# A change to a kernel

A Trainium2 kernel in raw Bass. Each change is traced through the code before it is run; then its result is given, and at the end why.

## The inputs

From the reference program:

~~~python
D_MODEL = 1024
BATCH = 1
SEQ = 512
DEPTH = 2
HEAD_DIM = 64
A_HEADS = 8
A_KV_HEADS = 2
B_HEADS = 8
B_KV_HEADS = 2
IDX_HEADS = 8
IDX_DIM = 64
WINDOW = 128
BLOCK = 128
TOPK_MAX = 256
ROPE_THETA = 10000.0
D_FF = ((-(-8 * D_MODEL // 3)) + 255) // 256 * 256
ALPHA = (2.0 * DEPTH) ** 0.25
BETA = (8.0 * DEPTH) ** -0.25
A_Q = A_HEADS * HEAD_DIM
A_KV = A_KV_HEADS * HEAD_DIM
B_Q = B_HEADS * HEAD_DIM
B_KV = B_KV_HEADS * HEAD_DIM
I_Q = IDX_HEADS * IDX_DIM
I_K = IDX_DIM
I_W = IDX_HEADS
_PIECES = [A_Q, A_KV, A_KV, B_Q, B_KV, B_KV, I_Q, I_K]
SPLITS = [int(v) for v in np.cumsum(_PIECES)]
D_IN = SPLITS[-1] + I_W
kernel_name = "hybrid_swa_sink_dsa_deepnorm_adaln"
_drawn_inputs = setup_inputs
def setup_inputs(seed: int = 0) -> dict:
    key = jax.random.key(seed)
    ks = jax.random.split(key, 20)
    f32 = jnp.float32
    nrm = lambda k, shape, s: jax.random.normal(k, shape, f32) * s
    x = nrm(ks[0], (BATCH, SEQ, D_MODEL), 1.0)
    c = nrm(ks[1], (BATCH, D_MODEL), 1.0)
    offset = jax.random.randint(ks[2], (BATCH, 1), 0, 1024, dtype=jnp.int32)
    positions = offset + jnp.arange(SEQ, dtype=jnp.int32)[None, :]
    w_ada = nrm(ks[3], (DEPTH, D_MODEL, 6 * D_MODEL), 0.5 * D_MODEL ** -0.5)
    b_ada = nrm(ks[4], (DEPTH, 6 * D_MODEL), 0.01)
    col_scale = np.ones((D_IN,), np.float32)
    col_scale[SPLITS[1]:SPLITS[2]] = BETA
    col_scale[SPLITS[4]:SPLITS[5]] = BETA
    w_in = nrm(ks[5], (DEPTH, D_MODEL, D_IN), D_MODEL ** -0.5) * jnp.asarray(col_scale)
    attn_sinks = nrm(ks[6], (DEPTH, A_HEADS), 1.0)
    g_a = 1.0 + nrm(ks[7], (DEPTH, A_Q), 0.02)
    g_b = 1.0 + nrm(ks[8], (DEPTH, B_Q), 0.02)
    w_o = nrm(ks[9], (DEPTH, A_Q + B_Q, D_MODEL), BETA * (A_Q + B_Q) ** -0.5)
    ln1_g = 1.0 + nrm(ks[10], (DEPTH, D_MODEL), 0.02)
    ln1_b = nrm(ks[11], (DEPTH, D_MODEL), 0.02)
    w_gate = nrm(ks[12], (DEPTH, D_MODEL, D_FF), D_MODEL ** -0.5)
    w_up = nrm(ks[13], (DEPTH, D_MODEL, D_FF), D_MODEL ** -0.5)
    w_down = nrm(ks[14], (DEPTH, D_FF, D_MODEL), BETA * D_FF ** -0.5)
    ln2_g = 1.0 + nrm(ks[15], (DEPTH, D_MODEL), 0.02)
    ln2_b = nrm(ks[16], (DEPTH, D_MODEL), 0.02)
    return {"x": x, "c": c, "positions": positions, "w_ada": w_ada, "b_ada": b_ada,
            "w_in": w_in, "attn_sinks": attn_sinks, "g_a": g_a, "g_b": g_b, "w_o": w_o,
            "ln1_g": ln1_g, "ln1_b": ln1_b, "w_gate": w_gate, "w_up": w_up, "w_down": w_down,
            "ln2_g": ln2_g, "ln2_b": ln2_b}
def setup_inputs(seed=0):
    import zlib
    import numpy as np
    out = dict(_drawn_inputs(seed))
    spreads = {}
    factors = {'attn_sinks': 4.013, 'g_a': 6.032, 'g_b': 5.72}
    for name, (base, spread) in spreads.items():
        noise = np.random.default_rng([zlib.crc32(name.encode()), seed]).standard_normal(out[name].shape)
        drawn = base * np.exp(spread * noise) if base else spread * noise
        out[name] = __import__('jax').numpy.asarray(drawn.astype(out[name].dtype))
    for name, factor in factors.items():
        out[name] = (out[name] * factor).astype(out[name].dtype)
    return out
~~~

## The kernel

This version passes the check below. Parts that the changes do not touch are left out, as marked.

~~~python
from contextlib import ExitStack
import numpy as np
import concourse.bass as bass
from concourse import mybir
F32 = mybir.dt.float32
F32R = mybir.dt.float32r
I32 = mybir.dt.int32
ALU = mybir.AluOpType
ACT = mybir.ActivationFunctionType
P = 128
D_MODEL, SEQ, DEPTH = 1024, 512, 2
HD = 64
# ... lines 13 to 20 left out
T = SEQ // P
KD = D_MODEL // P
# ... lines 23 to 25 left out
PW = 1024
# ... lines 27 to 31 left out
GU_P = (WO_P + 8, WO_P + 8 + 2 * FG[0] + FG[0])
DN_P = (GU_P[0] + 2 * FG[0], GU_P[1] + 2 * FG[1])
NP = DN_P[1] + FG[1]
RING = 4
assert NP % RING == 0 and NP == 92 and D_MODEL == 1024 and SEQ == 512
PHASES = [(C0P[c], CP[c]) for c in range(5)] + [(WO_P, 4), (WO_P + 4, 4)]
# ... lines 38 to 41 left out
GU_BANK = (4, 0)
UNITS = [("A", t) for t in range(T)] + [("B", 0), ("B", 1), ("B", 3), ("B", 2)]
IDX_TILES = (3, 2, 1)
# ... lines 45 to 69 left out
ROUND_TILES = {i: [t for t in IDX_TILES if i in ROUNDS_AT[t]] for i in range(64)}
MASKS_AT = {36: (1,), 41: (3,), 54: (2,)}
SH1, SC1, SH2, SC2, GT1, GT2 = range(6)
ADA_ORDER = ((0, SH1), (0, SC1), (0, SH2), (0, SC2), (0, GT1), (1, SH1), (1, SC1), (1, SH2), (1, SC2),
             (0, GT2), (1, GT1), (1, GT2))
# ... lines 75 to 81 stand in the diff
def keys_of(unit):
    kind, t = unit
    lo = max(t - 1, 0) * P if kind == "A" else 0
    return lo, (t + 1) * P
def build_trunk(nc, x, c_col, positions, inv_freq, weights, w_ada, b_ada, b_gate, ln_col, ln_row, sinks, g_col, out):
    with ExitStack() as ctx:
        def sb(name, shape, dt=F32, on=ctx):
            return on.enter_context(nc.sbuf_tensor(name, shape, dt))
        def sem(name):
            return ctx.enter_context(nc.semaphore(name))
        bank = [ctx.enter_context(nc.psum_tensor(f"bank{i}", [P, 512], F32)) for i in range(8)]
        w_raw = sb("w_raw", [P, RING, PW])
        w_hi = sb("w_hi", [P, RING, PW], F32R)
        w_lo = sb("w_lo", [P, RING, PW], F32R)
        xs = sb("xs", [P, T, D_MODEL])
        hT_hi = sb("hT_hi", [P, KD, SEQ], F32R)
        hT_lo = sb("hT_lo", [P, KD, SEQ], F32R)
        scratch = sb("scratch", [P, PW])
        ada_w = sb("ada_w", [P, RING, PW])
        ada_acc = sb("ada_acc", [P, 2, PW])
# ... lines 102 to 105 left out
        ones = sb("ones", [P, P])
# ... lines 107 to 110 left out
        modb = sb("modb", [P, 6 * DEPTH, KD])
        mod = sb("mod", [P, 6 * DEPTH, KD])
# ... lines 113 to 142 left out
        angles = pq[:, 1, 0:2]
        queries = qT[:].rearrange("p a b s -> p (a b s)")
        keys = kT[:].rearrange("p a b s -> p (a b s)")
        first_ada = [ada_w[:, n, :] for n in range(RING)]
        first_ada += [queries[:, n * PW:(n + 1) * PW] for n in range(4)]
        first_ada += [keys[:, n * PW:(n + 1) * PW] for n in range(2)]
        first_ada += [pT[:, 2 * n:2 * n + 2, :].rearrange("p a s -> p (a s)") for n in range(2)]
        first_ada += [pq[:, 0, 2 * n:2 * n + 2, :].rearrange("p a s -> p (a s)") for n in range(2)]
        first_ada += [pk[:].rearrange("p t n -> p (t n)"), g_row[:]]
# ... lines 152 to 169 left out
        hi_ready = sem("hi_ready")
        lo_ready = sem("lo_ready")
        piece_used = sem("piece_used")
        tile_done = sem("tile_done")
        x_transposed = sem("x_transposed")
        coef_ready = sem("coef_ready")
        h_scaled_dve = sem("h_scaled_dve")
# ... lines 177 to 217 left out
        ada_half = sem("ada_half")
        ada_scaled = sem("ada_scaled")
        ada_summed = sem("ada_summed")
        mod_taken = sem("mod_taken")
        mod_reduced = sem("mod_reduced")
        gate_in = [sem("gate_in0"), sem("gate_in1")]
        gt_spread = sem("gt_spread")
        gt_taken = sem("gt_taken")
# ... lines 226 to 231 stand in the diff
            return l * NP + p + 1
        def used(l, p):
            return RING + l * NP + p + 1
        def gained(p):
            l, j = p // NP, (p % NP - WO_P) % 4
# ... lines 237 to 240 left out
        def place(q, t):
            return WO0_ORDER.index(t) if q == WO0 else t
        def wait_phase(eng, l, q, t):
            if place(q, t) < T - 1:
                eng.wait_ge(tile_done, l * 33 + 3 * q + place(q, t) + 1)
# ... lines 246 to 251 stand in the diff
        def h_part(stage, t):
            return gt_row if stage == 0 and t % 2 else scratch
        def parts_free(eng, stage, t):
            back = 2 if stage == 0 else 1
            if stage > 0 or t >= back:
# ... lines 257 to 301 left out
        def rotate(engine, c, t, src=None):
# ... lines 303 to 308 left out
            engine.tensor_tensor(halves[1], halves[0][:, :, ::-1, :], halves[2], ALU.mult)
            return engine.tensor_tensor(a, v, over_heads(cos_t), ALU.mult)
        def rotate_sum(engine, c, t):
            _, (v, a, b) = rope_views(c, t)
            return engine.tensor_tensor(v, a, b, ALU.add)
        block = ctx.enter_context(nc.Block())
        @block.sync
        def _(sp):
            for n in range(2 * KD):
                sp.dma_start(first_ada[n], w_ada[n // KD, n % KD]).then_inc(ada_first_in[n], 16)
# ... lines 319 to 330 left out
            with sp.Fori(1, DEPTH * NP // RING) as i:
                for s in range(RING):
                    sp.wait_ge(lo_ready, i * RING + (s - RING + 1))
# ... lines 334 to 340 left out
        @block.gpsimd
        def _(pool):
# ... lines 343 to 365 left out
            def gain(l, j):
                p = l * NP + WO_P + j
                pool.wait_ge(raw_in[p % RING], 16 * (p // RING + 1))
                for cols, g in gained(p):
                    m = nc.gpsimd.tensor_scalar(w_raw[:, p % RING, cols], w_raw[:, p % RING, cols], g, None, ALU.mult)
                m.then_inc(weight_gained, 1)
            def gained_low_half(l, j):
                p = l * NP + WO_P + j
                pool.wait_ge(weight_gained, 8 * l + j + 1)
                pool.wait_ge(hi_ready, p + 1)
                nc.gpsimd.tensor_tensor(w_lo[:, p % RING, :], w_raw[:, p % RING, :],
                                        w_hi[:, p % RING, :].bitcast(F32), ALU.subtract).then_inc(lo_ready, 1)
            def affine(stage, t):
                pool.wait_ge(row_in, 32 * stage)
                pool.wait_ge(x_transposed, at_tile(stage, t))
                for half in range(2):
                    cols = slice(half * HALF, (half + 1) * HALF)
                    m = nc.gpsimd.tensor_tensor(xs[:, t, cols], xs[:, t, cols], g_row[:, cols], ALU.mult)
                m.then_inc(affine_scaled, 1)
                pool.wait_ge(affine_scaled, t + 1)
                for half in range(2):
                    cols = slice(half * HALF, (half + 1) * HALF)
                    m = nc.gpsimd.tensor_tensor(xs[:, t, cols], xs[:, t, cols], b_row[:, cols], ALU.add)
# ... lines 389 to 397 left out
            nc.gpsimd.memset(ones[:], 1.0).then_inc(consts, 1)
# ... lines 399 to 406 left out
            for g in range(2):
                first, total = SUM_FIRST[g][:2]
                for i, n in enumerate(SUM_FIRST[g][1:]):
# ... lines 410 to 412 left out
                    nc.gpsimd.tensor_tensor(first_ada[total], first_ada[total], first_ada[n if i else first], ALU.add)\
# ... lines 414 to 466 left out
        @block.tensor
        def _(pe):
            nc.tensor.sem_inc(piece_used, RING)
            def wait_piece(l, p):
                pe.wait_ge(hi_ready, converted(l, p))
                pe.wait_ge(lo_ready, converted(l, p))
            def split_product(dst, a_hi, a_lo, b_hi, b_lo, first, last):
# ... lines 474 to 480 stand in the diff
                else:
                    pe.wait_ge(xhat_ready, at_tile(stage - 1, t))
# ... lines 483 to 511 stand in the diff
                    pe.matmul(bank[7][:, 0:2 * P], ident[:], band[:], start=True, stop=True)
            def spread_gate(l, which, b):
                g = ADA_ORDER.index((l, (GT1, GT2)[which]))
                pe.wait_ge(ada_used, (g + 1) * KD)
                for half in range(2):
                    m = pe.matmul(bank[b + half][:], ones[:], ada_acc[:, acc_of(g), half * 512:(half + 1) * 512],
                                  start=True, stop=True)
                m.then_inc(gt_spread, 1)
            def accumulate(l, q, j0, j1, a_hi, a_lo, nk, width, wait_tile, wait_rows=None):
                p0, n = PHASES[q]
                for j in range(j0, j1):
                    wait_piece(l, p0 + j)
                    if wait_rows:
                        wait_rows(j)
                    s = slot(l, p0 + j)
                    for t in range(T):
# ... lines 528 to 530 left out
                        for kk in range(nk):
                            k = j * nk + kk
                            cols = slice(kk * width, (kk + 1) * width)
                            m = split_product(bank[BANKS[q] + t][:, 0:width], a_hi[:, k, rows], a_lo[:, k, rows],
                                              w_hi[:, s, cols], w_lo[:, s, cols],
# ... lines 536 to 540 left out
            def finish_tile(l, q, t, a_hi, a_lo, wait_tile):
                p0, n = PHASES[q]
# ... lines 543 to 545 left out
                for j in range(n - 4, n):
                    if t == 0:
                        wait_piece(l, p0 + j)
                    s = slot(l, p0 + j)
                    for kk in range(2):
                        k = 2 * j + kk
                        cols = slice(kk * 512, (kk + 1) * 512)
                        m = split_product(bank[BANKS[q] + t][:], a_hi[:, k, rows], a_lo[:, k, rows],
                                          w_hi[:, s, cols], w_lo[:, s, cols], k == 0, k == 2 * n - 1)
# ... lines 555 to 558 left out
            def project_first(l):
                p0, n = PHASES[0]
                def block(t, j):
                    s = slot(l, p0 + j)
                    if t == 0:
                        wait_piece(l, p0 + j)
                    if j == 0:
                        pe.wait_ge(h_lo, at_tile(2 * l, t))
                        if l > 0:
                            pe.wait_ge(z_done, at_z(l - 1, DN11, t))
                    rows = slice(t * P, (t + 1) * P)
                    for kk in range(CK[0]):
                        k = j * CK[0] + kk
                        cols = slice(kk * CW[0], (kk + 1) * CW[0])
                        m = split_product(bank[BANKS[0] + t][:], hT_hi[:, k, rows], hT_lo[:, k, rows],
                                          w_hi[:, s, cols], w_lo[:, s, cols], k == 0, k == KD - 1)
                    if t == T - 1:
                        m.then_inc(piece_used, 1)
                    elif j == n - 1:
                        m.then_inc(tile_done, 1)
                def first_blocks():
                    def products(j, rows_part, cols_part, first=False):
                        s = slot(0, p0 + j)
                        for kk in range(CK[0]):
                            k = j * CK[0] + kk
                            pe.matmul(bank[BANKS[0]][:], rows_part[:, k, 0:P],
                                      cols_part[:, s, kk * CW[0]:(kk + 1) * CW[0]], start=first and kk == 0,
                                      stop=False)
                    pe.wait_ge(h_hi, at_tile(0, 0))
                    for j in range(2):
                        pe.wait_ge(hi_ready, converted(0, p0 + j))
                        products(j, hT_hi, w_hi, j == 0)
                    pe.wait_ge(lo_ready, converted(0, p0))
                    products(0, hT_hi, w_lo)
                    pe.wait_ge(h_lo, at_tile(0, 0))
                    for j in range(2):
# ... lines 595 to 605 stand in the diff
                        for t in range(2):
                            block(t, n - 1)
                        continue
                    for j in range(n):
                        for t in (2 * pair, 2 * pair + 1):
                            block(t, j)
                        if pair == 0 and j == 1:
                            transpose_x(2 * l, T - 1, 4)
            def project(l, c, j0, j1):
# ... lines 615 to 623 left out
                accumulate(l, c, j0, j1, hT_hi, hT_lo, CK[c], CW[c], wait_tile)
            def finish_queries(l, t):
                p0, n = PHASES[2]
                rows = slice(t * P, (t + 1) * P)
                for j in range(2, n):
                    if t == 0:
                        wait_piece(l, p0 + j)
                    s = slot(l, p0 + j)
                    for kk in range(CK[2]):
                        k = j * CK[2] + kk
                        cols = slice(kk * CW[2], (kk + 1) * CW[2])
                        m = split_product(bank[BANKS[2] + t][:], hT_hi[:, k, rows], hT_lo[:, k, rows],
                                          w_hi[:, s, cols], w_lo[:, s, cols], False, k == KD - 1)
# ... lines 637 to 640 left out
            def project_keys(l, j, tiles):
                p = PHASES[3][0] + j
                s = slot(l, p)
                for t in tiles:
# ... lines 645 to 649 left out
                    for kk in range(CK[3]):
                        k = j * CK[3] + kk
                        cols = slice(kk * CW[3], (kk + 1) * CW[3])
                        m = split_product(bank[BANKS[3] + t][:, 0:CW[3]], hT_hi[:, k, rows], hT_lo[:, k, rows],
                                          w_hi[:, s, cols], w_lo[:, s, cols], k == 0, k == KD - 1)
# ... lines 655 to 658 left out
            def wait_bank2(l, before):
# ... lines 660 to 665 left out
                else:
                    pe.wait_ge(proj_evac, at_evac(l, 3, T - 1))
                    if l == 0:
                        pe.wait_ge(mod_taken, 3)
# ... lines 670 to 757 left out
            def project_qb(l, t, j):
# ... lines 759 to 765 left out
                for kk in range(CK[4]):
                    k = j * CK[4] + kk
                    cols = slice(kk * CW[4], (kk + 1) * CW[4])
                    m = split_product(bank[QB_BANK][:], hT_hi[:, k, rows], hT_lo[:, k, rows],
                                      w_hi[:, s, cols], w_lo[:, s, cols], k == 0, k == KD - 1)
# ... lines 771 to 774 left out
            def out_first(l, t):
                p0, n = PHASES[WO0]
# ... lines 777 to 782 left out
                for j in range(n):
                    if t == WO0_ORDER[0]:
                        wait_piece(l, p0 + j)
                    s = slot(l, p0 + j)
                    for kk in range(2):
                        k = 2 * j + kk
                        cols = slice(kk * 512, (kk + 1) * 512)
                        m = split_product(bank[t][:], hT_hi[:, k, rows], hT_lo[:, k, rows],
                                          w_hi[:, s, cols], w_lo[:, s, cols], k == 0, k == KD - 1)
# ... lines 792 to 817 left out
            def gate_up(l, g):
                s0 = slot(l, GU_P[g])
                b0 = GU_BANK[g]
                def wait_turn(j, i):
                    pe.wait_ge(hi_ready, i * 4 + converted(l, GU_P[g] + j))
                    pe.wait_ge(lo_ready, i * 4 + converted(l, GU_P[g] + j))
                    pe.wait_ge(gate_read if j % 2 == 0 else gu_ready, i * 2 + (gu_before(l, g) + j // 2 + 1))
                def product(j, cols):
                    s = (s0 + j) % RING
                    for k in range(KD):
                        w = slice(k * P, (k + 1) * P)
                        m = split_product(bank[b0 + j][:, cols], w_hi[:, s, w], w_lo[:, s, w],
                                          hT_hi[:, k, cols], hT_lo[:, k, cols], k == 0, k == KD - 1)
                    return m
                def reduce_ada(i):
                    pe.wait_ge(ada_used, i * KD + 5 * KD)
                    for k in range(KD):
                        m = pe.matmul(bank[3][:, k:k + 1], ada_acc[:, 1, k * P:(k + 1) * P], ones[:, 0:1],
# ... lines 836 to 859 left out
            def down(l, g, half):
# ... lines 861 to 865 left out
                def wait_tile(t):
# ... lines 867 to 870 left out
                    elif q == DN00 and t == T - 1:
                        pe.wait_ge(mod_taken, ADA_COLUMNS)
# ... lines 873 to 886 left out
                accumulate(l, q, 0, PHASES[q][1] - 4, gu_hi, gu_lo, 2, 512, wait_tile)
                for t in range(T):
                    finish_tile(l, q, t, gu_hi, gu_lo, wait_tile)
                    if l + 1 < DEPTH and t > 0:
                        transpose_x(2 * l + 2, t - 1, 4)
# ... lines 892 to 904 stand in the diff
                project(l, 1, 0, 4)
                project(l, 2, 0, 1)
                for t in range(T):
                    transpose_q(l, 0, t)
# ... lines 909 to 930 left out
                def wait_wo1(t):
# ... lines 932 to 936 left out
                    if l == 0 and t == 3:
                        pe.wait_ge(mod_taken, 4)
# ... lines 939 to 945 left out
                for t in range(T):
                    finish_tile(l, WO1, t, hT_hi, hT_lo, wait_wo1)
# ... lines 948 to 955 left out
        @block.scalar
        def _(act):
            conv = [0]
            def convert(l, upto):
                while conv[0] < min(l * NP + upto, DEPTH * NP):
                    p = conv[0]
                    if WO_P <= p % NP < WO_P + 8:
                        act.wait_ge(weight_gained, 8 * l + p % NP - WO_P + 1)
                    else:
                        act.wait_ge(raw_in[p % RING], 16 * (p // RING + 1))
                    act.wait_ge(piece_used, p + 1)
                    nc.scalar.activation(w_hi[:, p % RING, :], w_raw[:, p % RING, :], ACT.Copy).then_inc(hi_ready, 1)
                    conv[0] += 1
            def build_h(stage, t, b0, upto):
                act.wait_ge(coef_ready, stage + 1)
                act.wait_ge(x_transposed, at_tile(stage, t))
                parts_free(act, stage, t)
                if t == 0 and stage % 2 == 1:
                    act.wait_ge(yT_lo, at_unit(stage // 2, 7))
                    act.wait_ge(gt_taken, 2 * (stage // 2) + 1)
                elif t == 0 and stage > 0:
                    act.wait_ge(gt_taken, stage)
                for k in range(dve_chunks(stage, t), KD):
                    m = nc.scalar.activation(h_part(stage, t)[:, k * P:(k + 1) * P],
                                             bank[b0 + 2 * (t % 2) + k // 4][:, (k % 4) * P:(k % 4 + 1) * P],
                                             ACT.Identity, scale=hcoef[:, stage, 0, k:k + 1],
                                             bias=hcoef[:, stage, 1, k:k + 1])
                m.then_inc(h_scaled_act, 1)
                convert(stage // 2, upto)
                act.wait_ge(h_scaled_act, at_tile(stage, t))
                act.wait_ge(h_scaled_dve, scaled_dve(stage, t))
                nc.scalar.activation(hT_hi[:, :, t * P:(t + 1) * P],
                                     h_part(stage, t)[:].rearrange("p (k s) -> p k s", k=KD), ACT.Copy)\
                    .then_inc(h_hi, 1)
# ... lines 990 to 1028 left out
            def relu(l, i, h):
                act.wait_ge(idx_scored, 24 * l + 8 * i + h + 1)
                part = index_bank(h)[:, 0:(IDX_TILES[i] + 1) * P]
                nc.scalar.activation(part, part, ACT.Relu).then_inc(relu_done, 1)
# ... lines 1033 to 1059 left out
            def split_y(l, u):
# ... lines 1061 to 1063 left out
                nc.scalar.activation(hT_hi[:, k0:k0 + 4, t * P:(t + 1) * P],
                                     bank[2][:].rearrange("p (k s) -> p k s", k=4), ACT.Copy).then_inc(yT_hi, 1)
            def attention(l):
                for i in range(64 + LAG_SPLIT):
# ... lines 1068 to 1078 left out
                    for lag, part in ((LAG_NORM, square_y), (LAG_SCALE, scale_y), (LAG_SPLIT, split_y)):
                        if (i - lag) % 8 == 7 and i > lag:
                            part(l, (i - lag) // 8)
# ... lines 1082 to 1085 left out
            def feed(l, g):
                p0 = GU_P[g]
                f0 = gu_before(l, g)
                s0 = slot(l, p0)
                with act.Fori(0, FG[g] // 2) as i:
                    for f in range(2):
                        act.wait_ge(piece_used, i * 4 + used(l, p0 + 2 * f))
                        nc.scalar.activation(silu_g[:, f, :], bank[GU_BANK[g] + 2 * f][:], ACT.Silu)\
                            .then_inc(gate_read, 1)
                        for j in (2 * f + 4, 2 * f + 5):
                            s = (s0 + j) % RING
                            act.wait_ge(raw_in[s], i * 16 + 16 * ((l * NP + p0 + j) // RING + 1))
                            act.wait_ge(piece_used, i * 4 + (l * NP + p0 + j + 1))
                            nc.scalar.activation(w_hi[:, s, :], w_raw[:, s, :], ACT.Copy).then_inc(hi_ready, 1)
# ... lines 1100 to 1104 left out
            act.dma_start(angles[:, 0, 0:32], inv_freq.to_broadcast([P, 32])).then_inc(pos_in, 16)
            act.dma_start(angles[:, 0, 32:36].bitcast(I32), positions).then_inc(pos_in, 16)
            for dst, src in ((modb[:], b_ada), (lnc[:], ln_col), (gcol[:], g_col)):
# ... lines 1108 to 1110 left out
            nc.scalar.activation(cc[:, 1, :], cc[:, 0, :], ACT.Silu).then_inc(rope_table, 1)
            nc.scalar.sem_inc(gate_read, 2)
            act.wait_ge(rope_table, 1)
            for n in SUM_FIRST[0] + SUM_FIRST[1]:
                act.wait_ge(ada_first_in[n], 16)
# ... lines 1116 to 1125 stand in the diff
                        convert(l, C0P[2] + 2)
                    for t in range(T):
                        if (l, c) != (0, 0):
                            evacuate(l, c, t)
                        if c == 0 and t == 1:
# ... lines 1131 to 1154 left out
                for t in range(2):
                    build_h(2 * l + 1, t, 0, 0)
                convert(l, GU_P[0] + 3)
                for t in range(2, T):
                    build_h(2 * l + 1, t, 0, GU_P[0] + 4)
# ... lines 1160 to 1166 left out
                if l + 1 < DEPTH:
                    for t in range(2):
                        build_h(2 * l + 2, t, 4, 0)
                    convert(l + 1, 3)
                    for t in range(2, T):
                        build_h(2 * l + 2, t, 4, 4)
        @block.vector
        def _(dve):
# ... lines 1175 to 1177 left out
            def step(ins):
                steps[0] += 1
                ins.then_inc(dve_step, 1)
                dve.wait_ge(dve_step, steps[0])
            def convert(l, upto):
                while conv[0] < min(l * NP + upto, DEPTH * NP):
                    p = conv[0]
                    dve.wait_ge(hi_ready, p + 1)
                    if WO_P + 4 <= p % NP < WO_P + 8:
                        dve.wait_ge(weight_gained, 8 * l + p % NP - WO_P + 1)
                        dve.wait_ge(lo_ready, p)
                    nc.vector.tensor_tensor(w_lo[:, p % RING, :], w_raw[:, p % RING, :],
                                            w_hi[:, p % RING, :].bitcast(F32), ALU.subtract).then_inc(lo_ready, 1)
                    conv[0] += 1
# ... lines 1192 to 1197 left out
            def first_vector(g):
                for i, n in enumerate(VECTOR_FIRST[g]):
# ... lines 1200 to 1203 left out
                    for half in range(2):
                        cols = slice(half * HALF, (half + 1) * HALF)
                        done = 8 * g + 2 * i + half
                        out = ada_acc[:, g, cols] if n == VECTOR_FIRST[g][-1] else bank[half][:]
                        c = cc[:, 1, n % KD:n % KD + 1]
                        if i == 0:
                            if g > 0:
                                dve.wait_ge(ada_half, 8)
                            m = nc.vector.tensor_scalar(out, first_ada[n][:, cols], c, None, ALU.mult)
                        else:
                            dve.wait_ge(ada_half, done - 1)
                            m = nc.vector.scalar_tensor_tensor(out=out, in0=first_ada[n][:, cols], scalar=c,
                                                               in1=bank[half][:], op0=ALU.mult, op1=ALU.add)
                        m.then_inc(ada_half, 1)
            def ada_piece(n, k, g):
                dve.wait_ge(ada_in[n % RING], 16 * ((n - 2 * KD) // RING + 1))
                acc = ada_acc[:, acc_of(g), :]
                if k == 0:
# ... lines 1222 to 1224 left out
                        dve.wait_ge(mod_reduced, min(g - 1, ADA_COLUMNS))
                    nc.vector.tensor_scalar(acc, ada_w[:, n % RING, :], cc[:, 1, 0:1], None, ALU.mult)\
                        .then_inc(ada_used, 1)
                else:
                    nc.vector.scalar_tensor_tensor(out=acc, in0=ada_w[:, n % RING, :], scalar=cc[:, 1, k:k + 1],
# ... lines 1230 to 1238 stand in the diff
                sh = mod[:, ADA_ORDER.index((l, (SH1, SH2)[second])), :]
                sc = mod[:, ADA_ORDER.index((l, (SC1, SC2)[second])), :]
                nc.vector.scalar_tensor_tensor(out=hcoef[:, stage, 0, :], in0=sc, scalar=1.0,
                                               in1=lnc[:, stage, 0, :], op0=ALU.add, op1=ALU.mult)
                step(nc.vector.scalar_tensor_tensor(out=hcoef[:, stage, 1, :], in0=sc, scalar=1.0,
                                                    in1=lnc[:, stage, 1, :], op0=ALU.add, op1=ALU.mult))
                nc.vector.tensor_tensor(hcoef[:, stage, 1, :], hcoef[:, stage, 1, :], sh, ALU.add)\
                    .then_inc(coef_ready, 1)
                dve.wait_ge(coef_ready, stage + 1)
            def take_gate(l, which, b):
                dve.wait_ge(gate_in[which], 16 * (l + 1))
                dve.wait_ge(gt_spread, 2 * l + which + 1)
                for half in range(2):
                    cols = slice(half * HALF, (half + 1) * HALF)
                    m = nc.vector.scalar_tensor_tensor(out=gt_row[:, cols], in0=bank[b + half][:], scalar=1.0,
                                                       in1=scratch[:, cols], op0=ALU.add, op1=ALU.add)
                m.then_inc(gt_taken, 1)
                dve.wait_ge(gt_taken, 2 * l + which + 1)
            def scale_h(stage, t, b0):
                dve.wait_ge(x_transposed, at_tile(stage, t))
# ... lines 1259 to 1265 stand in the diff
            def split_h(stage, t):
                dve.wait_ge(h_hi, at_tile(stage, t))
                cols = slice(t * P, (t + 1) * P)
                nc.vector.tensor_tensor(hT_lo[:, :, cols], h_part(stage, t)[:].rearrange("p (k s) -> p k s", k=KD),
                                        hT_hi[:, :, cols].bitcast(F32), ALU.subtract).then_inc(h_lo, 1)
            def rope(l, c, t):
# ... lines 1272 to 1274 left out
                step(rotate(nc.vector, c, t))
# ... lines 1276 to 1286 left out
            def add_index_head(l, i, h):
# ... lines 1288 to 1291 left out
                part = index_bank(h)[:, 0:w]
                sc = scores[:, SC_AT[t]:SC_AT[t] + w]
                weight = wi[:, t, h:h + 1]
                if h == 0:
                    nc.vector.tensor_scalar(sc, part, weight, None, ALU.mult).then_inc(idx_acc, 1)
                else:
                    nc.vector.scalar_tensor_tensor(out=sc, in0=part, scalar=weight, in1=sc, op0=ALU.mult, op1=ALU.add)\
                        .then_inc(idx_acc, 1)
                dve.wait_ge(idx_acc, n + 1)
                if h == HEADS - 1:
                    own = scores[:, SC_AT[t] + t * P:SC_AT[t] + w]
                    step(nc.vector.tensor_tensor(own, own, band[:, P:2 * P], ALU.add))
# ... lines 1304 to 1323 left out
            def top_mask(t):
                sc = scores[:, SC_AT[t]:SC_AT[t] + (t + 1) * P]
                dve.wait_ge(dve_step, top_step[t])
                step(nc.vector.tensor_scalar(sc, sc, CUT, NEG, ALU.is_gt, ALU.mult))
            def mask_scores(l, u, h):
# ... lines 1329 to 1344 left out
                nc.vector.tensor_tensor_reduce(out=prob[:, n % P_RING, 0:hi - lo], in0=s_bank(n)[:, 0:hi - lo],
                                               in1=mask, scale=-(HD ** -0.5), scalar=start, op0=ALU.add,
# ... lines 1347 to 1357 left out
            def norm_y(l, u):
# ... lines 1359 to 1362 left out
                if kind == "A":
                    dve.wait_ge(sink_exp, 4 * l + u + 1)
                    step(nc.vector.tensor_tensor(es[:, b, :], rowsum[:, b, :], es[:, b, :], ALU.add))
                    total = es[:, b, :]
                step(nc.vector.reciprocal(recip[:, b, :], total))
# ... lines 1368 to 1370 left out
                nc.vector.tensor_tensor(y[:, b, :].rearrange("p (h d) -> p h d", h=HEADS),
                                        bank[b][:].rearrange("p (h d) -> p h d", h=HEADS),
                                        recip[:, b, :].unsqueeze(2).to_broadcast([P, HEADS, HD]), ALU.mult)\
                    .then_inc(y_normed, 1)
            def ask_root(l, u):
                n = rs_index(l, u)
                dve.wait_ge(y_squared, at_unit(l, u))
                nc.vector.tensor_scalar(rs_in[:, n:n + 1], mean_sq[:, u % 2, :], RMS_EPS, None, ALU.add)\
                    .then_inc(rs_asked, 1)
            def split_y(l, u):
# ... lines 1381 to 1384 left out
                nc.vector.tensor_tensor(hT_lo[:, k0:k0 + 4, cols], bank[2][:].rearrange("p (k s) -> p k s", k=4),
                                        hT_hi[:, k0:k0 + 4, cols].bitcast(F32), ALU.subtract).then_inc(yT_lo, 1)
            def residual(l, q, t, first):
# ... lines 1388 to 1392 left out
                nc.vector.tensor_tensor(ztmp[:], bank[BANKS[q] + t][:], gt_row[:, cols], ALU.mult)\
                    .then_inc(z_done, 1)
                dve.wait_ge(z_done, at_z(l, q, place(q, t)))
                step(nc.vector.scalar_tensor_tensor(out=xs[:, t, cols], in0=xs[:, t, cols],
                                                    scalar=ALPHA if first else 1.0, in1=ztmp[:],
                                                    op0=ALU.mult, op1=ALU.add))
# ... lines 1399 to 1401 left out
            def moments(l, second, t):
                r = rs_index(l, 8 + 4 * second + t)
                dve.wait_ge(dve_step, steps[0])
                step(nc.vector.bn_aggr(mean_var[:, t, :], stats[:, t, :, :]))
                nc.vector.tensor_scalar(rs_in[:, r:r + 1], mean_var[:, t, 1:2], LN_EPS, None, ALU.add)\
                    .then_inc(rs_asked, 1)
            def normalise(l, second, t):
                r = rs_index(l, 8 + 4 * second + t)
                dve.wait_ge(rs_done, r + 1)
                nc.vector.tensor_scalar(xs[:, t, :], xs[:, t, :], mean_var[:, t, 0:1], rs_out[:, r:r + 1],
                                        ALU.subtract, ALU.mult).then_inc(xhat_ready, 1)
            def output_tile(t):
                r = rs_index(DEPTH - 1, 12 + t)
                dve.wait_ge(row_in, 32 * 2 * DEPTH)
                for half in range(2):
                    cols = slice(half * HALF, (half + 1) * HALF)
                    m = nc.vector.scalar_tensor_tensor(out=xs[:, t, cols], in0=xs[:, t, cols],
                                                       scalar=mean_var[:, t, 0:1], in1=g_row[:, cols],
                                                       op0=ALU.subtract, op1=ALU.mult)
                step(m)
                dve.wait_ge(rs_done, r + 1)
                for half in range(2):
                    cols = slice(half * HALF, (half + 1) * HALF)
                    nc.vector.scalar_tensor_tensor(out=xs[:, t, cols], in0=xs[:, t, cols],
                                                   scalar=rs_out[:, r:r + 1], in1=b_row[:, cols],
                                                   op0=ALU.mult, op1=ALU.add).then_inc(out_ready, 1)
            def last_tiles(l, q, b0):
# ... lines 1429 to 1443 left out
                for t in range(2, T):
                    convert_next(t + 1)
                    scale_h(stage, t, b0)
# ... lines 1447 to 1449 left out
            def affine(stage, t):
                dve.wait_ge(row_in, 32 * stage)
                dve.wait_ge(x_transposed, at_tile(stage, t))
                step(nc.vector.tensor_tensor(xs[:, t, :], xs[:, t, :], g_row[:], ALU.mult))
                nc.vector.tensor_tensor(xs[:, t, :], xs[:, t, :], b_row[:], ALU.add).then_inc(affine_done, 1)
                dve.wait_ge(affine_done, at_tile(stage - 1, t))
            def rope_tables():
                two_pi = 2.0 * np.pi
                c1 = np.float32(np.round(two_pi * 2 ** 8) / 2 ** 8)
                c2 = np.float32(np.round((two_pi - float(c1)) * 2 ** 20) / 2 ** 20)
                c3 = np.float32(two_pi - float(c1) - float(c2))
                magic = 1.5 * 2 ** 23
                pos_f = top8[:, 0, 0:T]
                step(nc.vector.tensor_copy(pos_f, angles[:, 0, 32:36].bitcast(I32)))
                ang = angles[:, 0, 64:192]
                for t in range(T):
# ... lines 1466 to 1472 stand in the diff
                step(nc.vector.tensor_scalar(turns, turns, -magic, None, ALU.add))
                r = angles[:, 1, 0:256]
                for i in range(2):
                    m = nc.vector.scalar_tensor_tensor(out=r[:, i * 128:(i + 1) * 128],
# ... lines 1477 to 1485 stand in the diff
                nc.vector.tensor_scalar(r, r, pi, -pi, ALU.min, ALU.max).then_inc(rope_angle, 1)
            def rope_signs():
                dve.wait_ge(rope_table, 2)
                s = angles[:, 1, 0:128].rearrange("p (t d) -> p t d", t=T)
                c = angles[:, 1, 128:256].rearrange("p (t d) -> p t d", t=T)
                nc.vector.tensor_scalar(sin_t[:, :, 0:32], s, -1.0, None, ALU.mult)
# ... lines 1492 to 1495 left out
            def attention(l):
                for i in range(64 + LAG_SPLIT):
# ... lines 1498 to 1512 left out
                    for lag, part in ((LAG_NORM, norm_y), (LAG_ROOT, ask_root), (LAG_SPLIT, split_y)):
                        if (i - lag) % 8 == 7 and i > lag:
                            part(l, (i - lag) // 8)
# ... lines 1516 to 1522 left out
            def feed(l, g):
                p0 = GU_P[g]
                f0 = gu_before(l, g)
                s0 = slot(l, p0)
                with_ada = (l, g) == (0, 0)
                def low_half(i, j):
                    s = (s0 + j) % RING
                    dve.wait_ge(hi_ready, i * 4 + converted(l, p0 + j))
                    nc.vector.tensor_tensor(w_lo[:, s, :], w_raw[:, s, :], w_hi[:, s, :].bitcast(F32),
                                            ALU.subtract).then_inc(lo_ready, 1)
                def ada_pieces(i, acc, k0, k1):
                    for k in range(k0, k1):
                        n = 4 * KD + k
                        dve.wait_ge(ada_in[n % RING], i * (16 * KD // RING) + 16 * ((n - 2 * KD) // RING + 1))
                        if k == 0:
                            m = nc.vector.tensor_scalar(acc, ada_w[:, n % RING, :], cc[:, 1, 0:1], None, ALU.mult)
                        else:
                            dve.wait_ge(ada_used, i * KD + n)
                            m = nc.vector.scalar_tensor_tensor(out=acc, in0=ada_w[:, n % RING, :],
                                                               scalar=cc[:, 1, k:k + 1], in1=acc,
                                                               op0=ALU.mult, op1=ALU.add)
                        m.then_inc(ada_used, 1)
                for i0, i1 in ((0, 1), (1, 5), (5, 6)) if with_ada else ((0, FG[g] // 2),):
                    with dve.Fori(i0, i1) as i:
                        for f in range(2):
                            if with_ada and i0 > 0:
                                ada_pieces(i, ada_acc[:, acc_of(4 + i0), :], 4 * f, 4 * f + 4)
                            low_half(i, 2 * f + 4)
                            dve.wait_ge(piece_used, i * 4 + used(l, p0 + 2 * f + 1))
                            dve.wait_ge(gate_read, i * 2 + (f0 + f + 1 + 2))
                            nc.vector.tensor_tensor(gu[:, f, :], bank[GU_BANK[g] + 2 * f + 1][:], silu_g[:, f, :],
                                                    ALU.mult).then_inc(gu_ready, 1)
                            low_half(i, 2 * f + 5)
                            dve.wait_ge(gu_hi_ready, i * 2 + (f0 + f + 1))
                            at = bass.ds(i * 2 + f, 1)
                            nc.vector.tensor_tensor(gu_lo[:, at, :], gu[:, f:f + 1, :],
                                                    gu_hi[:, at, :].bitcast(F32), ALU.subtract)\
                                .then_inc(gu_lo_ready, 1)
                            dve.wait_ge(gu_lo_ready, i * 2 + (f0 + f + 1))
                        if with_ada and i1 == 5:
                            dve.wait_ge(mod_reduced, i + 4)
                            nc.vector.tensor_tensor(mod[:, bass.ds(i + 4, 1), :],
                                                    bank[3][:, 0:KD].unsqueeze(1),
                                                    modb[:, bass.ds(i + 4, 1), :], ALU.add).then_inc(mod_taken, 1)
                if with_ada:
                    dve.wait_ge(mod_taken, ADA_COLUMNS)
# ... lines 1569 to 1571 left out
            nc.vector.sem_inc(ada_used, 2 * KD)
            dve.wait_ge(rope_table, 1)
            first_vector(0)
            first_vector(1)
            dve.wait_ge(small_in, 16 * 4)
# ... lines 1577 to 1583 stand in the diff
                if t == 0:
                    convert(0, 1)
                if t == 1:
                    convert(0, 3)
                split_h(0, t)
                convert(0, (2, 4, 4, 4)[t])
            for l in range(DEPTH):
# ... lines 1591 to 1625 left out
                if l == 0:
                    take_mod(2, 2)
# ... lines 1628 to 1632 left out
                if l == 0:
                    take_mod(3, 7)
# ... lines 1635 to 1705 left out
def kernel(x, c, positions, w_ada, b_ada, w_in, attn_sinks, g_a, g_b, w_o,
# ... lines 1707 to 1715 left out
    one, zero = np.ones((D_MODEL,), np.float32), np.zeros((D_MODEL,), np.float32)
# ... lines 1717 to 1720 left out
    before = np.concatenate([np.stack([one, zero])[None], rows[:-1]])
# ... lines 1722 to 1745 left out
~~~

## The check

Each version is built for the chip and then run in the instruction-level simulator with its race detector on. The run must end, and the outputs must be finite and agree with the reference within bounds. A version can fail by a data race, a semaphore race, a deadlock, NaN or inf, wrong values, a read of memory that it has not written, or a refusal by the build. The simulator fills memory that was never written with NaN and refuses most reads of bytes that still belong to an earlier tile.

## Change 1, to the kernel above

~~~diff
--- before.py
+++ after.py
@@ -75,7 +75,7 @@
 ADA_COLUMNS = 8
 SUM_FIRST = ((1, 3, 5, 7), (8, 9, 10))
 VECTOR_FIRST = ((0, 2, 4, 6), (11, 12, 13, 14, 15))
-MOD_WIDE = 64
+MOD_WIDE = (P, 64)
 TAKEN = -3.3e38
 CUT = -3.1e38
 NEG = -1.0e38
@@ -226,6 +226,9 @@
         dve_step = sem("dve_step")
         rope_angle = sem("rope_angle")
         rope_table = sem("rope_table")
+        def mod_column(g, k, n):
+            b, at = (2 + k // 4, (k % 4) * P) if g == 0 else (6, k * 64)
+            return bank[b][:, at:at + n]
         def acc_of(g):
             return g % 2 if g < 5 else int(g not in (9, 11))
         def converted(l, p):
@@ -246,6 +249,8 @@
             else:
                 eng.wait_ge(piece_used, used(l, PHASES[q][0] + PHASES[q][1] - 1))
         def dve_chunks(stage, t):
+            if stage == 0 and t == 0:
+                return 5
             return 0 if stage > 0 and t < 2 else 4
         def scaled_dve(stage, t):
             return t + 1 if stage == 0 else T + 2 * (stage - 1) + max(t - 1, 0)
@@ -474,7 +479,7 @@
                 pe.matmul(dst, a_hi, b_hi, start=first, stop=False)
                 pe.matmul(dst, a_hi, b_lo, start=False, stop=False)
                 return pe.matmul(dst, a_lo, b_hi, start=False, stop=last)
-            def transpose_x(stage, t, b0, blocks=range(KD)):
+            def transpose_x(stage, t, b0):
                 if stage == 0:
                     pe.wait_ge(x_in[t], 16)
                     pe.wait_ge(consts, 4)
@@ -483,29 +488,27 @@
                 if t >= 2:
                     pe.wait_ge(h_scaled_dve, scaled_dve(stage, t - 2))
                     pe.wait_ge(h_scaled_act, at_tile(stage, t - 2))
-                for k in blocks:
+                for k in range(KD):
                     m = pe.transpose(bank[b0 + 2 * (t % 2) + k // 4][:, (k % 4) * P:(k % 4 + 1) * P],
                                      xs[:, t, k * P:(k + 1) * P], ident[:])
-                if blocks[-1] == KD - 1:
-                    m.then_inc(x_transposed, 1)
+                m.then_inc(x_transposed, 1)
             def reduce_mod(g, b):
                 pe.wait_ge(ada_used, (g + 1) * KD)
                 for k in range(KD):
                     m = pe.matmul(bank[b][:, k:k + 1], ada_acc[:, g % 2, k * P:(k + 1) * P], ones[:, 0:1],
                                   start=True, stop=True)
                 m.then_inc(mod_reduced, 1)
-            def first_mod(g, vector):
-                if vector:
-                    pe.wait_ge(ada_half, (8, 18)[g])
-                    part = ada_acc[:, g, :]
-                else:
+            def first_mod(g, vector, first):
+                if not vector:
                     pe.wait_ge(ada_summed, (3, 5)[g])
-                    part = first_ada[SUM_FIRST[g][1]]
+                part = ada_acc[:, g, :] if vector else first_ada[SUM_FIRST[g][1]]
                 for k in range(KD):
-                    m = pe.matmul(bank[2 + g][:, k * MOD_WIDE:(k + 1) * MOD_WIDE], part[:, k * P:(k + 1) * P],
-                                  ones[:, 0:MOD_WIDE], start=not vector and k == 0, stop=vector,
-                                  skip_group_check=True)
-                if vector:
+                    if vector and k % 4 == 0:
+                        pe.wait_ge(ada_half, (8, 18)[g] - 1 + k // 4)
+                    m = pe.matmul(mod_column(g, k, MOD_WIDE[g]), part[:, k * P:(k + 1) * P],
+                                  ones[:, 0:MOD_WIDE[g]], start=first and k % (512 // MOD_WIDE[g]) == 0,
+                                  stop=not first, skip_group_check=True)
+                if not first:
                     m.then_inc(mod_reduced, 1)
             def keep_clock(count):
                 for n in range(count):
@@ -595,11 +598,15 @@
                         products(j, hT_lo, w_hi)
                     pe.wait_ge(lo_ready, converted(0, p0 + 1))
                     products(1, hT_hi, w_lo)
+                    transpose_x(0, 2, 4)
+                    pe.wait_ge(hi_ready, converted(0, p0 + 2))
+                    products(2, hT_hi, w_hi)
+                    products(2, hT_lo, w_hi)
+                    pe.wait_ge(lo_ready, converted(0, p0 + 2))
+                    products(2, hT_hi, w_lo)
                 for pair in range(2):
                     if l == 0 and pair == 0:
                         first_blocks()
-                        transpose_x(0, 2, 4)
-                        block(0, 2)
                         for j in range(n - 1):
                             block(1, j)
                         transpose_x(0, T - 1, 4)
@@ -892,13 +899,14 @@
             pe.wait_ge(consts, 4)
             pe.wait_ge(ada_scaled, 2)
             keep_clock(11)
-            first_mod(0, False)
-            first_mod(0, True)
-            keep_clock(3)
-            first_mod(1, False)
-            transpose_x(0, 0, 4, range(KD // 2))
-            first_mod(1, True)
-            transpose_x(0, 0, 4, range(KD // 2, KD))
+            first_mod(0, True, True)
+            first_mod(0, False, False)
+            keep_clock(6)
+            first_mod(1, False, True)
+            first_mod(1, True, False)
+            pe.wait_ge(rope_table, 2)
+            transpose_x(0, 0, 4)
+            pe.wait_ge(mod_taken, 2)
             transpose_x(0, 1, 4)
             for l in range(DEPTH):
                 project_first(l)
@@ -1116,10 +1124,12 @@
                 nc.scalar.activation(first_ada[n], first_ada[n], ACT.Copy, scale=cc[:, 1, n % KD:n % KD + 1])\
                     .then_inc(ada_scaled, 1)
             act.wait_ge(rope_angle, 1)
-            nc.scalar.activation(angles[:, 1, 0:256], angles[:, 1, 0:256], ACT.Sin).then_inc(rope_table, 1)
+            nc.scalar.activation(angles[:, 1, 0:256], bank[5][:, 0:2 * P], ACT.Sin).then_inc(rope_table, 1)
+            convert(0, 1)
+            build_h(0, 0, 4, 0)
             convert(0, 2)
-            for t in range(T):
-                build_h(0, t, 4, (0, 3, 4, 4)[t])
+            for t in range(1, T):
+                build_h(0, t, 4, (None, 3, 4, 4)[t])
             for l in range(DEPTH):
                 for c in range(2):
                     if c == 1:
@@ -1230,9 +1240,14 @@
                                                    in1=acc, op0=ALU.mult, op1=ALU.add).then_inc(ada_used, 1)
             def take_mod(g, b):
                 dve.wait_ge(mod_reduced, g + 1)
-                sums = bank[b][:, 0:KD * MOD_WIDE:MOD_WIDE] if g < 2 else bank[b][:, 0:KD]
-                nc.vector.tensor_tensor(mod[:, g, :], sums, modb[:, g, :], ALU.add)\
-                    .then_inc(mod_taken, 1)
+                if g == 0:
+                    for k in (0, 4):
+                        m = nc.vector.tensor_tensor(mod[:, g, k:k + 4], bank[2 + k // 4][:, 0:4 * P:P],
+                                                    modb[:, g, k:k + 4], ALU.add)
+                else:
+                    sums = bank[b][:, 0:64 * KD:64] if g == 1 else bank[b][:, 0:KD]
+                    m = nc.vector.tensor_tensor(mod[:, g, :], sums, modb[:, g, :], ALU.add)
+                m.then_inc(mod_taken, 1)
                 dve.wait_ge(mod_taken, g + 1)
             def h_coefficients(stage):
                 l, second = stage // 2, stage % 2
@@ -1259,7 +1274,7 @@
                 parts_free(dve, stage, t)
                 for k in range(dve_chunks(stage, t)):
                     m = nc.vector.tensor_scalar(h_part(stage, t)[:, k * P:(k + 1) * P],
-                                                bank[b0 + 2 * (t % 2)][:, k * P:(k + 1) * P],
+                                                bank[b0 + 2 * (t % 2) + k // 4][:, (k % 4) * P:(k % 4 + 1) * P],
                                                 hcoef[:, stage, 0, k:k + 1], hcoef[:, stage, 1, k:k + 1],
                                                 ALU.mult, ALU.add)
                 m.then_inc(h_scaled_dve, 1)
@@ -1466,7 +1481,7 @@
                     m = nc.vector.tensor_scalar(ang[:, t * 32:(t + 1) * 32], angles[:, 0, 0:32],
                                                 pos_f[:, t:t + 1], None, ALU.mult)
                 step(m)
-                turns = angles[:, 0, 192:448]
+                turns = bank[4][:, P:3 * P]
                 nc.vector.tensor_scalar(turns[:, 0:128], ang, 1.0 / two_pi, None, ALU.mult)
                 step(nc.vector.tensor_scalar(turns[:, 128:256], ang, 1.0 / two_pi, 0.25, ALU.mult, ALU.add))
                 step(nc.vector.tensor_scalar(turns, turns, magic, None, ALU.add))
@@ -1477,9 +1492,12 @@
                                                        in0=turns[:, i * 128:(i + 1) * 128], scalar=-float(c1),
                                                        in1=ang, op0=ALU.mult, op1=ALU.add)
                 step(m)
-                for c in (c2, c3):
-                    step(nc.vector.scalar_tensor_tensor(out=r, in0=turns, scalar=-float(c), in1=r,
-                                                        op0=ALU.mult, op1=ALU.add))
+                step(nc.vector.scalar_tensor_tensor(out=r, in0=turns, scalar=-float(c2), in1=r,
+                                                    op0=ALU.mult, op1=ALU.add))
+                reduced = bank[5][:, 0:2 * P]
+                step(nc.vector.scalar_tensor_tensor(out=reduced, in0=turns, scalar=-float(c3), in1=r,
+                                                    op0=ALU.mult, op1=ALU.add))
+                r = reduced
                 step(nc.vector.tensor_scalar(r[:, 128:256], r[:, 128:256], float(np.float32(np.pi / 2)), None,
                                              ALU.add))
                 pi = float(np.nextafter(np.float32(np.pi), np.float32(0)))
@@ -1577,7 +1595,7 @@
             take_mod(0, 2)
             rope_signs()
             step(nc.vector.tensor_scalar(nsink[:], nsink[:], -1.0, None, ALU.mult))
-            take_mod(1, 3)
+            take_mod(1, 6)
             h_coefficients(0)
             for t in range(T):
                 scale_h(0, t, 4)
~~~

### Trace

1. The hunks in order.
- `MOD_WIDE` becomes the pair (128, 64).
- `mod_column` places group 0 in banks 2 and 3, four 128-wide columns each, and group 1 in bank 6, eight 64-wide columns.
- `dve_chunks(0, 0)` returns 5.
- `transpose_x` loses `blocks`.
- `first_mod` takes `first` and waits per half on `ada_half`.
- `first_blocks` gains `transpose_x(0, 2, 4)` and piece 2, replacing `block(0, 2)`.
- The PE preamble is reordered and gains waits on `rope_table` 2 and `mod_taken` 2.
- ACT: Sin reads bank 5; `convert(0, 1)`, then `build_h(0, 0)`, then `convert(0, 2)`.
- `take_mod` reads the new columns; `scale_h` indexes the bank by `k // 4`.
- `rope_tables` puts `turns` in bank 4 and `reduced` in bank 5; `take_mod(1, 6)`.

2. `mod_column` geometry. For g=0, k=0..3 fills bank 2 at 0, 128, 256, 384; k=4..7 does so in bank 3. `start` is true where k % 4 == 0, so k=0 and k=4, once per bank. For g=1, 512 // 64 = 8, so only k=0 starts; k=7 ends at column 512. The Trainium skill's PSUM page says `first_mm` clears the bits of the whole bank on the quadrants written; later matmuls there overwrite where the bit is clear. The second call passes `first=False`, so no start, and it accumulates. `ones` is [P, P], so a width of 128 is in range. The sums close.

3. Is `ada_half` 7 the right first half? In `first_vector(0)` each i increments for half 0, then half 1; four entries give 8. The seventh is i=3, half 0, which writes `ada_acc[:, 0, cols]` for the first half. PE waits 7 at k=0 and 8 at k=4, where its columns begin at 512. For g=1 five entries bring the total to 18; PE waits 17, then 18. All increments come from DVE in queue order. DVE may still be writing the other half, on disjoint bytes. Closed.

4. `mod_reduced`. Only the call with `not first` increments, once for g=0 and once for g=1, in that order. Both PE reads of a group precede it in PE order, so a reuse guard built on `mod_reduced` still covers `first_ada[3]` and `ada_acc`. The GpSimd waits for slot reuse are in lines left out.

5. `take_mod(0, 2)`. It reads `bank[2 + k // 4][:, 0:4 * P:P]`, elements 0, 128, 256, 384, four wide, into `mod[:, 0, k:k+4]`. Every column of a 128-wide product holds the same sum. One increment on the last instruction gives `mod_taken` 1; DVE is in order. Group 1 reads `bank[6][:, 0:512:64]`, eight elements. Each instruction has one PSUM input and one from `modb`. Legal.

6. Rope in PSUM. `turns = bank[4][:, P:3 * P]` is 256 wide; its halves are both written before `turns + magic` reads them. The c1 and c2 operations read `turns` from PSUM and `ang` or `r` from SBUF. The c3 operation writes `reduced` in bank 5 with the same kind of inputs. No instruction has two PSUM tensor inputs, and all are fp32. Afterwards `r = reduced`, so the π/2 add and the clamp act on bank 5; the clamp increments `rope_angle`. ACT waits `rope_angle` 1 and reads `bank[5][:, 0:2 * P]`. The Sin output overwrites `angles[:, 1, 0:256]`, last read by the c3 step. Values and order hold.

7. Can PE overwrite banks 4 and 5 too soon? The first PE access is `transpose_x(0, 0, 4)`, after `pe.wait_ge(rope_table, 2)`. `rope_table` gets 1 from Silu and 1 from Sin, both on ACT, so 2 means Sin finished, hence every DVE access to `turns` too. `keep_clock` writes bank 7 and `first_vector` uses banks 0 and 1. Closed by that wait.

8. Bank 6. `transpose_x(0, 1, 4)` writes banks 6 and 7, where group 1's sums lie. `pe.wait_ge(mod_taken, 2)` lets DVE finish `take_mod(1, 6)` first. Deadlock? DVE needs `mod_reduced` 2, issued earlier on PE, and `rope_signs` needs `rope_table` 2 from ACT, which waits on nothing from these transposes. No cycle.

9. Conversions. ACT gives `hi_ready` 1 before `build_h(0, 0)`. DVE: `scale_h(0, 0)`, `convert(0, 1)`, `split_h(0, 0)`, `convert(0, 2)`. ACT reaches `convert(0, 2)` after tile 0's `hT_hi`, which needs only `h_scaled_dve` 1. DVE at t=1 needs `hi_ready` 3, given inside `build_h(0, 1, 4, 3)` once `x_transposed` is 2. `hi_ready` 4 comes inside `build_h(0, 2)`, after `x_transposed` 3, for which PE needs `lo_ready` 2, `h_lo` 1 and tile 0's scalings. All are earlier on DVE and ACT. No cycle.

10. Piece 2 in `first_blocks`. The three products hi·hi, lo·hi, hi·lo match `split_product` in content. `start` is false because `first` defaults to False. `block(0, 2)` issued no increment, since t=0 is not T-1 and j=2 is not the last piece; none is lost. `h_lo` 1 was already awaited. `block(0, n - 1)` still stops the group. Waits on `hi_ready` and `lo_ready` converted(0, p0 + 2) stand in place of `wait_piece`. `transpose_x(0, 2, 4)` reuses banks 4 and 5 after `h_scaled_dve` 1 and `h_scaled_act` 1, each on the last chunk. Closed.

11. Five chunks on DVE. k=0..3 reads bank 4; k=4 reads `bank[5][:, 0:128]`. ACT starts at `range(5, 8)` and reads bank 5 columns 128 to 511. In `scratch` DVE writes columns 0..639, ACT 640..1023: disjoint, complete. Both engines wait `x_transposed` 1 and the coefficients, and nothing orders DVE's k=4 against ACT's k=5..7. Is that a conflict? The bytes are disjoint and both accesses are reads, so no data race in the sense of memory contents. The Trainium skill's PSUM page, however, counts simultaneous ScalarE and VectorE reads of one bank and quadrant as `PSUM_COLLISION`.

12. Overlap estimate for step 11. DVE performs four PSUM-source operations first, at roughly (120 + 128)/0.96 ≈ 258 ns each, so k=4 starts near 1.03 µs. ACT's three operations at about (172 + 128)/1.2 = 250 ns finish near 0.75 µs; at the dearer pointer-operand rate they take longer. Overlap is borderline in time and not excluded by a semaphore. Whether the check counts two reads as a conflict does not follow from the printed lines. This stays the open risk.

13. Weighing. Flags, halves, counts, orders and operands all close. The riskiest reuse is banks 4 and 5 between the rope tables and the transposes, closed by `pe.wait_ge(rope_table, 2)`. The only residue is the unordered read of bank 5 by ACT and DVE, which alters no bytes and is met only if read-read conflicts are flagged. The forecast is a pass, with a bank conflict as the alternative.

Verdict before the run: it passes the check (chance of passing: 66 in 100).

### Result

The version failed with a data race.

~~~text
PsumBankConflict: PSUM bank conflict (core 0): Activation READ(bank5) and the earlier DVE READ(bank5) both use PSUM bank 5, partitions 0-31, and nothing orders them: the earlier instruction is DVE instruction #49 and engine Activation is only synchronized with DVE instructions through #44.
Prior Instruction I-8193 : DVE TensorScalarPtr out=[dt.float32@scratch_set+512:[[1024, 128], [1, 128]]] in=[dt.float32@bank5_set:[[512, 128], [1, 128]], dt.float32@hcoef_set+4:[[64, 128], [1, 1]], dt.float32@hcoef_set+12:[[64, 128], [1, 1]]] op0=AluOpType.mult reverse0=False op1=AluOpType.add reverse1=False apply_transpose=False is_tensor_scalar_addr=False is_scalar_tensor_tensor=False is_tensor_tensor_scan=False negate_second_output=False  update:S[h_scaled_dve]++1
Current Instruction I-6330 : ACT Activation wait:S[x_transposed]>=1 out=[dt.float32@scratch_set+640:[[1024, 128], [1, 128]]] in=[dt.float32@bank5_set+128:[[512, 128], [1, 128]], dt.float32@hcoef_set+13:[[64, 128], [1, 1]], dt.float32@hcoef_set+5:[[64, 128], [1, 1]], 0] func=ActivationFunctionType.Identity 
~~~

## Trying a fix

Step 11 found this fault. DVE instruction #49 is the k=4 product, reading bank5 columns 0 to 127; the Activation read at bank5+128 is k=5, synchronized only through #44. `return 5` set it off. Removing it leaves bank 4 to DVE and bank 5 to ACT without another wait.

~~~diff
--- before.py
+++ after.py
@@ -250,6 +250,4 @@
                 eng.wait_ge(piece_used, used(l, PHASES[q][0] + PHASES[q][1] - 1))
         def dve_chunks(stage, t):
-            if stage == 0 and t == 0:
-                return 5
             return 0 if stage > 0 and t < 2 else 4
         def scaled_dve(stage, t):
~~~

For tile 0, DVE now takes k=0..3 from bank 4 and ACT takes k=4..7 from bank 5; together they still fill `scratch`, and each still increments once, so no count moves. Bank 5's earlier use by the rope angles is ordered before the transposes by `rope_table` 2. The remaining risk is a second fault in the new preamble or in piece 2 of `first_blocks`, hidden behind the first. The printed waits there close, so a pass is likely. Chance of passing: 85 in 100.

The patched version passed the check.

The pass confirms that with four chunks on DVE, tile 0's scaling is clean, and that no second fault that the check reports stood behind it; the patched version was not run on a chip. It cures the fault by separating the banks and adds no wait. It gives up the fifth chunk on DVE, which leaves `k // 4` in `scale_h` always 0. Keeping five chunks would need an order between the two engines' reads of bank 5, for example `build_h` awaiting `h_scaled_dve` 1 before its scaling loop at tile 0; that version was not run.

## Why change 1 failed

The Trainium skill's PSUM page decides the case: two engines on one bank and quadrant at the same time collide, read against read and disjoint columns included. Before the change four chunks on each engine kept them in different banks, so the common wait for `x_transposed` was enough. On a chip an overlap would raise `PSUM_COLLISION`, with wrong read data measured; that this pair overlaps there was not run.

The trace in hindsight. Step 11 found the pair and the page's rule; step 12 then left it an "open risk" because "Whether the check counts two reads as a conflict does not follow from the printed lines". Step 13's "Flags, halves, counts, orders and operands all close" was false for the orders: step 11 had already said that nothing orders these reads. A race check asks for that order, so the durations in step 12 could not settle it, and they assumed a common start that the code does not enforce.

Step 13's "which alters no bytes and is met only if read-read conflicts are flagged" looks at the bytes of PSUM alone. The page measures wrong data for colliding readers, and those readers fill `scratch`.

Step 7's "hence every DVE access to `turns` too" holds, because the clamp follows on DVE after awaited steps.

To carry over. When a change moves the split of a tile's chunks between VectorE and ScalarE, list the PSUM banks each then touches; a shared bank and quadrant needs an ordering wait, even for two reads of disjoint columns.
